# A change to a kernel

A Trainium2 kernel in raw Bass. Each change is traced through the code before it is run; then its result is given, and at the end why.

## The inputs

From the reference program:

~~~python
D_MODEL = 1024
BATCH = 1
SEQ = 512
DEPTH = 2
DEC_BATCH = 8
DEC_SEQ = 8
PAST_LEN = 2048
PAGE_SIZE = 128
N_A_LAYERS = DEPTH // 2
N_B_LAYERS = DEPTH - N_A_LAYERS
A_EXPAND = 128
A_HEADS = D_MODEL // A_EXPAND
A_DK = A_EXPAND
A_DV = D_MODEL // A_HEADS
A_CHUNK = 64
B_HEADS = 16
B_HEAD_DIM = D_MODEL // B_HEADS
Q_BLOCK = 128
D_FF = ((8 * D_MODEL // 3 + 255) // 256) * 256
RMS_EPS = 1e-6
MASK_VALUE = -1e30
MIN_F = 1e-30
kernel_name = 'hgrn2_fox_yoco_step'
F32 = jnp.float32
_drawn_inputs = setup_inputs
def setup_inputs(seed: int = 0) -> dict:
    key = jax.random.key(seed)
    ks = jax.random.split(key, 24)
    n_pages = PAST_LEN // PAGE_SIZE
    n_used = DEC_BATCH * n_pages
    n_pool = (5 * n_used + 3) // 4
    res = (2 * DEPTH) ** -0.5
    sd = D_MODEL ** -0.5
    def nrm(k, shape, s):
        return s * jax.random.normal(k, shape, F32)
    def gain(k, shape):
        return 1.0 + 0.05 * jax.random.normal(k, shape, F32)
    page_table = jax.random.permutation(ks[6], n_pool)[:n_used].reshape(DEC_BATCH, n_pages).astype(jnp.int32)
    return {
        'x_prompt': nrm(ks[0], (BATCH, SEQ, D_MODEL), 1.0),
        'x_sample': nrm(ks[1], (DEC_BATCH, DEC_SEQ, D_MODEL), 1.0),
        'state_hgrn': nrm(ks[2], (N_A_LAYERS, DEC_BATCH, A_HEADS, A_DK, A_DV), 0.5),
        'cache_k': nrm(ks[3], (n_pool, PAGE_SIZE, B_HEADS, B_HEAD_DIM), 1.0),
        'cache_v': nrm(ks[4], (n_pool, PAGE_SIZE, B_HEADS, B_HEAD_DIM), 1.0),
        'cache_logf': jax.nn.log_sigmoid(3.0 + jax.random.normal(ks[5], (n_pool, PAGE_SIZE, B_HEADS), F32)),
        'page_table': page_table,
        'a_norm': gain(ks[7], (N_A_LAYERS, D_MODEL)),
        'a_w_in': nrm(ks[8], (N_A_LAYERS, D_MODEL, 2 * A_HEADS * A_DK + 2 * A_HEADS * A_DV), sd),
        'a_lb': nrm(ks[9], (N_A_LAYERS, A_HEADS * A_DK), 0.5),
        'a_onorm': gain(ks[10], (N_A_LAYERS, A_DV)),
        'a_w_out': nrm(ks[11], (N_A_LAYERS, A_HEADS * A_DV, D_MODEL), sd * res),
        'kv_norm': gain(ks[12], (D_MODEL,)),
        'w_kvf': nrm(ks[13], (D_MODEL, 2 * B_HEADS * B_HEAD_DIM + B_HEADS), sd),
        'b_f': 3.0 + nrm(ks[14], (B_HEADS,), 0.1),
        'k_norm': gain(ks[15], (B_HEAD_DIM,)),
        'b_norm': gain(ks[16], (N_B_LAYERS, D_MODEL)),
        'b_wq': nrm(ks[17], (N_B_LAYERS, D_MODEL, B_HEADS * B_HEAD_DIM), sd),
        'q_norm': gain(ks[18], (N_B_LAYERS, B_HEAD_DIM)),
        'b_wo': nrm(ks[19], (N_B_LAYERS, B_HEADS * B_HEAD_DIM, D_MODEL), sd * res),
        'ffn_norm': gain(ks[20], (DEPTH, D_MODEL)),
        'w_gate_up': nrm(ks[21], (DEPTH, D_MODEL, 2 * D_FF), sd),
        'w_down': nrm(ks[22], (DEPTH, D_FF, D_MODEL), (D_FF ** -0.5) * res),
    }
def setup_inputs(seed=0):
    import zlib
    import numpy as np
    out = dict(_drawn_inputs(seed))
    spreads = {}
    factors = {'cache_logf': 2.934, 'a_onorm': 3.198, 'b_norm': 8.0, 'q_norm': 8.0}
    for name, (base, spread) in spreads.items():
        noise = np.random.default_rng([zlib.crc32(name.encode()), seed]).standard_normal(out[name].shape)
        drawn = base * np.exp(spread * noise) if base else spread * noise
        out[name] = __import__('jax').numpy.asarray(drawn.astype(out[name].dtype))
    for name, factor in factors.items():
        out[name] = (out[name] * factor).astype(out[name].dtype)
    return out
~~~

## The kernel

This version passes the check below. Parts that the changes do not touch are left out, as marked.

~~~python
from contextlib import ExitStack
import numpy as np
import concourse.bass as bass
from concourse import mybir
F32 = mybir.dt.float32
F32R = mybir.dt.float32r
I32 = mybir.dt.int32
ACT = mybir.ActivationFunctionType
ALU = mybir.AluOpType
AX = mybir.AxisListType
P = 128
D = 1024
KD = D // P
# ... lines 14 to 16 left out
T = SEQ + NS
# ... lines 18 to 91 left out
class FirstNorm:
    def __init__(self, k, st, gain, room):
        self.k, self.gain = k, gain
        flat, late = k.xT[:].rearrange("p k n -> p (k n)"), k.fh_plain[:, 2 * KD * T:2 * KD * T + 2 * D]
        late = late.rearrange("p (c f n) -> p c f n", c=2, f=KD)
        kept = flat[:, KD * T - 2 * D:].rearrange("p (f c n) -> p c f n", f=KD, c=2)
# ... lines 98 to 101 left out
        self.gainrow, self.junk = room[0:1, 0:D], room[:, D:3 * D].rearrange("p (a f n) -> p a f n", a=2, f=KD)
# ... lines 103 to 107 left out
        self.one, self.warm = room[0:1, 3 * D:3 * D + P], room[0:1, 3 * D + P:3 * D + P + 1]
# ... lines 109 to 212 left out
        bank = self.raw_bank(f)
# ... lines 214 to 228 left out
def hgrn_layer(k, gain, next_weights):
    nc, ps = k.nc, k.ps
    names = ("high", "low", "used", "evicted", "squashed", "floored", "keyed", "ones", "prefix", "suffix", "early", "late", "decayed", "even",
             "turned", "scored", "rowed", "keyrows", "picked", "attended", "placed", "masked", "read", "state", "advanced",
             "output", "squared", "meant", "logged", "rstd", "gain", "gated", "yhigh", "ylow", "consts", "sloaded", "pstored", "stored",
# ... lines 234 to 238 left out
    Q, F, V, G = range(UNITS)
# ... lines 240 to 243 left out
    with ExitStack() as st:
# ... lines 245 to 258 left out
        S, s0 = sb("S", [P, 4, P]), sb("s0", [P, NB, P])
# ... lines 260 to 269 left out
        xh, xl = k.fh[:, 0:KD, :], k.fh[:, KD:2 * KD, :]
# ... lines 271 to 274 left out
        with nc.Block() as block:
# ... lines 276 to 316 left out
            def _(pe):
# ... lines 318 to 337 left out
                def scores(h):
# ... lines 339 to 343 left out
                    if h > 0:
                        if turns[h] == 6:
                            pe.wait_ge(e["logged"], h)
# ... lines 347 to 407 left out
                def means(h):
                    pe.wait_ge(e["squared"], h + 1)
                    pe.wait_ge(e["advanced"], h + 1)
                    if h == H - 1:
                        pe.wait_ge(e["logged"], h)
# ... lines 413 to 454 left out
            def _(act):
# ... lines 456 to 508 left out
                def head_rstd(h):
                    rs = outs[h][1]
                    act.wait_ge(e["meant"], h + 1)
                    act.activation(halves(rs[:]), ps[:, 6:8, 0:HALF], ACT.Ln, bias=k.eps[:, 0:1]).then_inc(e["logged"], 1)
                    act.wait_ge(e["logged"], h + 1)
# ... lines 514 to 585 left out
            def _(dve):
                STEPS = LEVELS + 1
# ... lines 588 to 721 left out
class PastDecay:
# ... lines 723 to 739 left out
    def room(self, st, x_at):
        k = self.k
        flat = k.xT[:].rearrange("p k n -> p (k n)")
        self.gathered, self.neg = flat[:, 0:PAST], flat[:, PAST:2 * PAST]
# ... lines 744 to 757 left out
    def store_rows(self, sp):
        sp.wait_ge(self.high, 4)
        sp.wait_ge(self.low, 4)
        for part in range(2):
            sp.dma_start(self.k.neg_decay[:, part], self.parts[:, part].bitcast(F32)).then_inc(self.stored, 16)
# ... lines 763 to 865 left out
class Pages:
    HOMES = 13
    EARLY, IN_STREAM = 7, 4
    LAG = 20
    STEPS = NB * PAGES // 2
# ... lines 871 to 893 left out
    def load(self, sp, l, number=None):
        which, m = self.order[l]
        if number is None:
# ... lines 897 to 902 left out
def attention(k, kf, qf, vrows, oT, past, pages, row_stored, room):
    nc, ps = k.nc, k.ps
    e = {n: k.sem("at_" + n) for n in (
        "const", "fixed", "selected", "filled", "scored", "saved", "mx", "max", "exp", "sum", "inv", "queries", "tailed",
        "vnew", "mixed", "om", "newrows", "headed", "cleared")}
    u = {n: k.sem("pa_" + n) for n in (
        "const", "rounded", "ones", "qhigh", "khigh", "qlow", "klow", "rows", "scored", "max", "exp", "inv", "scaled", "mixed", "done")}
# ... lines 910 to 933 left out
    def enter_units(n):
        if unit_pair(n - 1) is not None:
# ... lines 936 to 995 left out
    vn, ptt, headrow = room[:, 0:D], room[:, D:D + P], room[0:2 * BH, D + P:D + 2 * P]
    pages.add([far[:, 0, :], far[:, 1, :], vrows[:, 4, :]])
    assert len(pages.homes) == pages.HOMES
    sample = lambda flat: flat.rearrange("p (j n) -> p j n", j=KD)[:, :, SEQ:T]
# ... lines 1000 to 1011 left out
    with nc.Block() as block:
        @block.sync
        def _(sp):
            AHEAD = pages.HOMES // 4 + 2
            def page(l):
                number = pages.number(sp, l)
                if l >= pages.HOMES:
# ... lines 1019 to 1021 left out
                    else:
                        sp.wait_ge(e["mixed"], m + 1)
# ... lines 1024 to 1031 left out
            def new_values(c):
                if c >= 1:
                    sp.wait_ge(e["mixed"], c * PAGES)
# ... lines 1035 to 1053 left out
            for part in range(2):
                sp.dma_start(rown[part * BH:(part + 1) * BH].bitcast(F32), k.neg_new[part].rearrange("(b r) n -> r b n", r=BH)
# ... lines 1056 to 1064 left out
            for n in range(LAST + AHEAD):
                b = (n - AHEAD + 1) // SEQ_STEPS + 1
                if (n - AHEAD + 1) % SEQ_STEPS == 0 and 2 <= b < NB:
                    row(b)
                j = (n - AHEAD - 3 - FIRST_UNIT) // PAIR_STEPS + 1
                if (n - AHEAD - 3 - FIRST_UNIT) % PAIR_STEPS == 0 and 1 <= j < KD:
                    unit_rows(j)
                for c in range(NB):
                    if n == (mixed_last[c - 1] + AHEAD if c else AHEAD):
# ... lines 1074 to 1080 left out
        def _(pe):
# ... lines 1082 to 1142 left out
            def mix(m):
# ... lines 1144 to 1159 left out
                mm.then_inc(e["mixed"], 1)
# ... lines 1161 to 1193 left out
            def unit_mix(t):
# ... lines 1195 to 1203 left out
                mm.then_inc(u["mixed"], 1)
            for n in range(LAST + 1):
# ... lines 1206 to 1209 left out
                if turned is not None and n < KSTEPS:
# ... lines 1211 to 1222 left out
                if t is not None:
                    unit_score(2 * t)
                    unit_score(2 * t + 1)
                if turned is not None and n >= KSTEPS:
# ... lines 1227 to 1232 left out
                if turned is not None:
# ... lines 1234 to 1237 left out
        def _(act):
# ... lines 1239 to 1262 left out
            def probability(c, g):
                n = ring["prob", c, g]
                act.wait_ge(e["filled"], n + 1)
                if c > 0:
                    act.wait_ge(e["mixed"], (c - 1) * PAGES + 4 * g + 4)
# ... lines 1268 to 1287 left out
            def unit_copy(w):
                n, x = width(w), ring["unit", w]
                act.wait_ge(e["filled"], x + 1)
                if w >= 2:
                    act.wait_ge(u["mixed"], w // 2)
                act.activation(upt[:, 0, 0:n], ring_bank(x)[:, 0:n], ACT.Copy).then_inc(copied["act"], 1)
            def output(j):
                act.wait_ge(u["mixed"], 4 * j + 4)
                act.activation(oT[:, j * T:j * T + SEQ], ps[:, OUT_BANK, :], ACT.Copy).then_inc(u["done"], 1)
            act.wait_ge(past.shifted, 128)
            for n in range(LAST + 1):
# ... lines 1299 to 1310 left out
                if turned is not None and n < KSTEPS:
# ... lines 1312 to 1316 left out
                if n >= KSTEPS:
# ... lines 1318 to 1320 left out
                    if turned is not None:
                        unit_copy(2 * turned)
                if t is not None:
# ... lines 1324 to 1345 left out
        def _(pool):
            raw, high, low = (r[:, 0:KD, :] for r in k.ring)
            pool.memset(room[:, 0:D + P], 0.0).then_inc(e["cleared"], 1)
# ... lines 1349 to 1370 left out
        def _(dve):
# ... lines 1372 to 1402 left out
            def probability(c, g):
                n = ring["prob", c, g]
                dve.wait_ge(e["filled"], n + 1)
                if c > 0:
                    dve.wait_ge(e["mixed"], (c - 1) * PAGES + 4 * g + 4)
                dve.tensor_copy(pp[:, 4 * g:4 * g + 4, :], ring_bank(n).rearrange("p (a n) -> p a n", a=4)
                                ).then_inc(copied["dve"], 1)
            def new_probabilities(c):
                n = ring["new", c]
                dve.wait_ge(e["filled"], n + 1)
                if c > 0:
                    dve.wait_ge(e["mixed"], c * PAGES)
# ... lines 1415 to 1424 left out
            def outputs(c):
                dve.wait_ge(e["inv"], c + 1)
                dve.wait_ge(e["mixed"], (c + 1) * PAGES)
# ... lines 1428 to 1449 left out
            def unit_copy(w):
                n, x = width(w), ring["unit", w]
                dve.wait_ge(e["filled"], x + 1)
                if w >= 2:
                    dve.wait_ge(u["mixed"], w // 2)
# ... lines 1455 to 1459 left out
            for n in range(LAST + 1):
# ... lines 1461 to 1471 left out
                if turned is not None and n < KSTEPS:
# ... lines 1473 to 1483 left out
                if turned is not None and n >= KSTEPS:
                    unit_copy(2 * turned + 1)
                if t is not None:
# ... lines 1487 to 1490 left out
                if t is not None:
# ... lines 1492 to 1500 left out
class Split:
    def __init__(self, k, oT, high, low):
        self.k, self.o, self.high, self.low = k, oT[:].rearrange("p (k n) -> p k n", n=T), high, low
        self.rounded, self.rest = k.sem("sr_high"), k.sem("sr_low")
# ... lines 1505 to 1507 left out
    def vector(self, dve):
        for f in range(KD):
            dve.wait_ge(self.rounded, f + 1)
            dve.tensor_tensor(self.low[:, f, :], self.o[:, f, :], self.high[:, f, :].bitcast(F32), ALU.subtract).then_inc(self.rest, 1)
A22, A11, S1, S3, A12, S2, S4 = range(7)
def fast_products():
    return ((A11, 0, 0), (S1, 1, 2), (S2, 4, 0), (A12, 2, 1), (S3, 5, 0), (S4, 3, 2), (A22, 6, 0))
def trunk(k, name, gains, layer, w_first, split=None, heads=None, ready=0, begun=0, small=None, spilled=False):
    nc, ps, gain = k.nc, k.ps, gains[f"ffn{layer}"]
    e = {n: k.sem(f"{name}_{n}") for n in (
        "weighed", "high", "low", "used", "freed", "streamed", "squared", "added", "summed", "logged", "rstd", "xhigh", "xlow",
        "gated", "silu", "scaled", "product", "parthigh", "partlow", "poollow", "multiplied", "taken", "snapped", "gained", "crossed",
        "combhigh", "comblow", "hhigh", "hlow", "folded")}
    loaded = [k.sem(f"{name}_loaded{s}") for s in range(2)]
    fetched, later = ([k.sem(f"{name}_{n}{s}") for s in range(2)] for n in ("fetched", "later"))
    summed_up = [k.sem(f"{name}_sums{s}") for s in range(2)]
    restored = [k.sem(f"{name}_restored{f}") for f in range(KD)] if spilled else []
    chunks = [(0, 4), (4, 10), (10, 16), (16, KF)]
    C = len(chunks)
    ROWS = KD // 2
    UNITS = [("o", f) for f in range(KD)]
    for c, (first, end) in enumerate(chunks):
        UNITS += [("g", i) for i in range(first + (1 if c else 0), end)]
        if c < C - 1:
            UNITS += [("g", end)]
        UNITS += [("d", c, j) for j in range(ROWS)]
    TAIL = len(UNITS)
    if heads:
        UNITS += [("f", 0)] + [(g, j) for g in "qkv" for j in range(KD)]
    N = len(UNITS)
    sources = {"o": (w_first, 0), "f": (k.w["w_kvf"], 2 * D), "q": (k.w["b_wq"][0], 0), "k": (k.w["w_kvf"], 0), "v": (k.w["w_kvf"], D)}
    sh, sl = k.fh[:, 0:KD, :], k.fh[:, KD:2 * KD, :]
    def kind(n):
        return UNITS[n][0] if 0 <= n < N else ""
    def width(n):
        return BH if kind(n) == "f" else P
    def plain(n):
        return n if n < KD else KD + n - TAIL
    def bank(n):
        return 2 * (plain(n) % 2)
    PRODUCTS = fast_products()
    fast = list(range(KD, TAIL))
# ... lines 1550 to 1556 stand in the diff
        return kind(n) == "d" and kind(n - 1) == "g" and chunk_of[UNITS[n - 1][1]] == UNITS[n][1]
    def downs(n):
        order = ((A11, 0, 0), (A12, 0, 1), (S1, 1, 0), (A22, 1, 1))
        return [order[x] for x in ((0, 2, 1, 3) if own(n) else (0, 1, 2, 3))]
    def block_at(n, pos):
        return PRODUCTS[pos][0] if kind(n) == "g" else downs(n)[pos][0]
    def steps(n):
        return len(PRODUCTS) if kind(n) == "g" else 4
    def closing(n, tile):
        return max(pos for pos in range(4) if downs(n)[pos][1] == tile)
    step_at = [(n - KD, pos) for n in fast for pos in range(steps(n))]
    STEPS = len(step_at)
    base = [step_at.index((m, 0)) for m in range(F)] + [STEPS]
    by_pool = [0]
    for m, _ in step_at:
        by_pool.append(by_pool[-1] + (kind(KD + m) == "d"))
    def fetches(m):
        return 16 * 4 * (m // 2 + 1)
    def gates_before(m, parity=None):
        return sum(kind(KD + x) == "g" and parity in (None, x % 2) for x in range(m + 1))
    def place(m, pos):
        return ps[:, BANKS[m % 2][PRODUCTS[pos][2]], 0:HALF]
    def pairs_of(n):
        if kind(n) == "g":
            return list(range(KD // 2))
        first, end = chunks[UNITS[n][1]]
        return list(range(first // 2, end // 2))
    def out_banks(n, tile):
        return DOWN_BANKS[tile][(n - KD) % 2]
    def mixed(n):
        return UNITS[n - 1][1] if kind(n - 1) == "g" else None
    take, snap = {}, {}
    for n in fast:
        m = n - KD
        if mixed(n) is not None:
            take[m - 1, 6] = len(take)
        if kind(n) == "d":
            for tile in sorted(range(2), key=lambda x: closing(n, x)):
                take[m, closing(n, tile)] = len(take)
            continue
        for pos in (4, 5):
            take[m, pos] = len(take)
        for pos in range(3):
            snap[m, pos] = len(snap)
    def last_take(m):
        return take[m, 6 if kind(KD + m) == "g" else 3]
    def wait_low(eng, s):
        if by_pool[s]:
            eng.wait_ge(e["poollow"], by_pool[s])
        if s > by_pool[s]:
            eng.wait_ge(e["partlow"], s - by_pool[s])
    def combined(t):
        return 3 * (t // 2) + t % 2
    def crossings(t):
        return 4 * (t // 2) + t % 2
    with ExitStack() as st:
        sb = lambda n, shape, dt=F32: k.sb(st, f"{name}_{n}", shape, dt)
        wraw, wh, wl = k.ring
        flat = lambda ap: ap.rearrange("p k n -> p (k n)")
        rings = [flat(wraw[:])] + [flat(r[:]) for r in k.ring_plain]
        if small is None:
            small = sb("small", [P, 7 * T])
            up = k.fh_plain[:, 21 * T:22 * T]
        else:
            up = small[:, 7 * T:8 * T]
        gate = ps[:, 4:6, 0:HALF]
        kept = small[:, 0:2 * T].rearrange("p (s a n) -> p s a n", s=2, a=2)
        sq, up = small[:, 0:2 * T].rearrange("p (a n) -> p a n", a=2), up.rearrange("p (a n) -> p a n", a=2)
        even = small[:, 2 * T:2 * T + 3 * HALF].rearrange("p (b n) -> p b n", b=3)
        odd = small[:, 2 * T + 3 * HALF:6 * T].rearrange("p (b n) -> p b n", b=5)
        rstd = small[:, 6 * T:7 * T]
        if heads:
            heads.room(st, nc.alloc_sbuf_tensor_at("ai_parts", [P, 4, T], F32R, offset=nc.sbuf_base - 4 * 7 * T))
            heads.past.room(st, k.xT_at)
        else:
            turned, copied, stored, ended = (k.sem("y_" + n) for n in ("turned", "copied", "stored", "ended"))
            rows = [r[:, 0:5 * SEQ].rearrange("p (c n) -> p c n", c=5) for r in (k.xh_plain, k.xl_plain)]
# ... lines 1634 to 1640 stand in the diff
            return most, more
        def combination(t, part, b):
            most, more = blocks_of(part)
            return most[:, b, t // 2, :] if b < 4 else more[:, b - 4, t // 2, :]
        def combinations(t, part, group):
            most, more = blocks_of(part)
            return (most[:, 0:2, t // 2, :], more[:, 0:3, t // 2, :], most[:, 2:4, t // 2, :])[group]
        def hidden(i, part):
            return k.fh[:, part * HRING + i % HRING, :]
        def entered(i):
            return (odd if i % 2 else even)[:, 0:2, :]
        def source(group):
            return (even[:, 0:3:2, :], odd[:, 2:5, :], odd[:, 0:2, :])[group]
        def groups(t):
            return (1, 2) if t % 2 else (0,)
        def part(tile, n):
            first = plain(n) % 2 * KD
            return tile[:, first:first + KD, 0:width(n)]
        def out(n):
            return ps[0:width(n), bank(n):bank(n) + 2, 0:HALF]
        def operand(m, which, count=1):
            w = len(pairs_of(KD + m)) * P
            tile = (4 * which if which < A12 else {A12: 16, S2: 38, S4: 60}[which]) if m % 2 == 0 else 22 + 4 * which + (6 if which >= A12 else 0)
            r, at = divmod(tile, KF)
            ap = rings[r][:, at * P:(at + 4 * count) * P].rearrange("p (x n) -> p x n", x=count)[:, :, 0:w]
            return ap if count > 1 else ap[:, 0, :].rearrange("p (q n) -> p q n", n=P)
        def slot(s, part):
            return slots[part][s % SLOTS][:, 0:len(pairs_of(KD + step_at[s][0])) * P].rearrange("p (q n) -> p q n", n=P)
        def mean_bank(r):
            return 4 if r else 6
        def turned_bank(f):
            return 0 if f == KD - 1 else 4
        with nc.Block() as block:
            @block.sync
            def _(sp):
                def load(n):
                    if n < ready:
                        return
                    w, first = sources[kind(n)]
                    i = UNITS[n][1]
                    if n >= TAIL and plain(n) < KD + 2:
                        wait_low(sp, base[F - 1])
                    elif n >= 2:
                        sp.wait_ge(e["low"], plain(n) - 1)
                    sp.dma_start(part(wraw, n), w.rearrange("(k p) n -> p k n", p=P)[:, :, first + i * P:first + i * P + width(n)]
                                 ).then_inc(loaded[plain(n) % 2], 16)
                def fetch(n):
# ... lines 1688 to 1692 left out
                    else:
                        wait_low(sp, base[m - 1])
# ... lines 1695 to 1724 left out
                        sp.wait_ge(copied, end)
                        sp.dma_start(y_prompt[:, :, cols], rows[first // 4][:, 0:4, at]).then_inc(stored, 16)
                        sp.dma_start(y_sample[:, cols], rows[first // 4][0:NS, 4, at]).then_inc(stored, 16)
                    sp.wait_ge(ended, 1)
                    sp.dma_start(y_sample[:, D - P:D], rows[1][0:NS, 4, SEQ - P:SEQ]).then_inc(stored, 16)
                    sp.wait_ge(stored, 96)
            @block.tensor
            def _(pe):
                def mean(r):
                    pe.wait_ge(e["added"], (KD - 1) * (r + 1))
                    if r > 0:
                        pe.wait_ge(e["product"], KF)
                    for a in range(2):
                        mm = pe.matmul(ps[:, mean_bank(r) + a, 0:HALF], k.mean[:], rstd[:, a * HALF:(a + 1) * HALF], start=True, stop=True)
                    mm.then_inc(e["summed"], 1)
                def unit(n):
                    if plain(n) >= 2:
                        pe.wait_ge(e["freed"], plain(n) - 1)
                    if TAIL <= n < TAIL + 2:
                        pe.wait_ge(e["taken"], last_take(F - 2 + n - TAIL) + 1)
                    pe.wait_ge(e["low"], plain(n) + 1)
                    high, low = (sh, sl) if kind(n) == "o" else (k.xh, k.xl)
                    first = plain(n) % 2 * KD
                    for t in range(begun if n == 0 else 0, KD):
                        if split and n == 0:
                            pe.wait_ge(split.rest, t + 1)
                        if n == TAIL:
                            pe.wait_ge(e["xlow"], t + 1)
                            if t == 5:
                                mean(1)
                        for i, (wt, ap) in enumerate(((wh, high), (wh, low), (wl, high))):
                            for a in range(2):
                                mm = pe.matmul(ps[0:width(n), bank(n) + a, 0:HALF], wt[:, first + t, 0:width(n)],
                                               ap[:, t, a * HALF:(a + 1) * HALF], start=t == 0 and i == 0, stop=t == KD - 1 and i == 2)
                    mm.then_inc(e["used"], 1)
                def banks_ready(n, pos):
                    m = n - KD
                    if pos == 0:
                        if m >= 2:
                            pe.wait_ge(e["taken"], last_take(m - 2) + 1)
                        else:
# ... lines 1766 to 1771 stand in the diff
                        return
                    if kind(n - 1) == "d" and pos == (0 if m % 2 else 1):
                        pe.wait_ge(e["taken"], last_take(m - 1) + 1)
                    if pos in (2, 4, 5):
                        pe.wait_ge(e["snapped"], snap[m, {2: 0, 4: 2, 5: 1}[pos]] + 1)
                    if pos == 6:
                        pe.wait_ge(e["taken"], take[m, 4] + 1)
                def block_ready(n, pos):
                    s = base[n - KD] + pos
                    if kind(n) == "d":
                        pe.wait_ge(e["poollow"], by_pool[s + 1])
                    else:
                        pe.wait_ge(e["partlow"], s + 1 - by_pool[s + 1])
                    return [slots[i][s % SLOTS] for i in range(2)]
                def product(n, pos):
                    m, pairs = n - KD, pairs_of(n)
                    _, b, _ = PRODUCTS[pos]
                    banks_ready(n, pos)
                    high, low = block_ready(n, pos)
                    for t, q in enumerate(pairs):
                        if m == 0:
                            pe.wait_ge(e["comblow"], combined(2 * q) + (1 if b < 2 else 2 if b >= 4 else 3))
                        at = slice(t * P, (t + 1) * P)
                        for i, (wt, part) in enumerate(((high, 0), (high, 1), (low, 0))):
                            mm = pe.matmul(place(m, pos), wt[:, at], combination(2 * q, part, b), start=pos in (0, 1, 3) and t == 0 and i == 0,
                                           stop=t == len(pairs) - 1 and i == 2, skip_group_check=True)
                    mm.then_inc(e["multiplied"], 1)
                def down(n, pos):
                    pairs = pairs_of(n)
                    _, tile, x = downs(n)[pos]
                    opens = pos == min(y for y in range(4) if downs(n)[y][1] == tile)
                    closes = pos == closing(n, tile)
                    banks_ready(n, pos)
                    high, low = block_ready(n, pos)
                    first = out_banks(n, tile)
                    for t, q in enumerate(pairs):
                        i = 2 * q + x
                        if UNITS[n][2] == 0:
                            pe.wait_ge(e["hlow"], i + 1)
                        at = slice(t * P, (t + 1) * P)
                        for y, (wt, part) in enumerate(((high, 0), (high, 1), (low, 0))):
                            for a in range(2):
                                mm = pe.matmul(ps[:, first + a, 0:HALF], wt[:, at], hidden(i, part)[:, a * HALF:(a + 1) * HALF],
# ... lines 1815 to 1826 left out
                for n in range(N):
                    if n not in fast:
                        unit(n)
                    else:
                        for pos in range(steps(n)):
# ... lines 1832 to 1845 left out
            def _(act):
                def round_weights(n):
# ... lines 1848 to 1850 left out
                        act.sem_inc(e["high"], 1)
                        return
                    if n >= TAIL:
                        act.wait_ge(e["weighed"], n - TAIL + 1)
                    else:
                        act.wait_ge(loaded[n % 2], (n - ready) // 2 * 16 + 16)
                    if n == TAIL:
                        wait_low(act, STEPS)
                    elif n != TAIL + 1 and n >= 2:
                        act.wait_ge(e["used"], plain(n) - 1)
                    act.activation(part(wh, n), part(wraw, n), ACT.Copy).then_inc(e["high"], 1)
                def round_part(s):
                    if s >= STEPS:
                        return
                    m, pos = step_at[s]
                    which = block_at(KD + m, pos)
                    if s >= SLOTS:
                        act.wait_ge(e["multiplied"], s - SLOTS + 1)
                    if pos == 0:
                        act.wait_ge(fetched[m % 2], fetches(m))
                    if kind(KD + m) == "g":
                        gates = gates_before(m)
                        if which == A12:
                            act.wait_ge(later[m % 2], 16 * gates_before(m, m % 2))
                        if which in (S1, S3):
                            act.wait_ge(summed_up[m % 2], 16 * gates_before(m, m % 2))
                        if which in (S2, S4):
                            act.wait_ge(e["folded"], 2 * gates - (1 if which == S2 else 0))
                    act.activation(slot(s, 0), operand(m, which), ACT.Copy).then_inc(e["parthigh"], 1)
                def round_combinations(t):
                    act.wait_ge(e["crossed"], crossings(t) + (3 if t % 2 else 1))
                    for g in groups(t):
                        act.activation(combinations(t, 0, g), source(g), ACT.Copy).then_inc(e["combhigh"], 1)
                def round_hidden(i):
                    act.wait_ge(e["product"], i + 1)
                    if i >= HRING:
                        act.wait_ge(e["multiplied"], base[unit_at["d", chunk_of[i - HRING], ROWS - 1] - KD + 1])
                    act.activation(halves(hidden(i, 0)), entered(i), ACT.Copy).then_inc(e["hhigh"], 1)
                def stream(f):
                    act.wait_ge(e["streamed"], f + 1)
                    if f % 2 == 0 and f > 0:
# ... lines 1892 to 1899 stand in the diff
                        act.wait_ge(e["product"], KF)
                    if f % KD == 0:
                        act.activation(rstd[:], k.xT[:, 0, :], ACT.Square).then_inc(e["squared"], 1)
                        return
                    if f % KD >= 3 or f > KD:
                        act.wait_ge(e["added"], f // KD * (KD - 1) + max(f % KD - 2, 0))
                    act.activation(sq[:, f % 2, :], k.xT[:, f % KD, :], ACT.Square).then_inc(e["squared"], 1)
                def finished(n):
                    j = UNITS[n][2]
                    for a in range(2):
                        act.wait_ge(e["taken"], take[n - KD, closing(n, a)] + 1)
                        act.activation(k.xh[:, 2 * j + a, :], k.xT[:, 2 * j + a, :], ACT.Copy).then_inc(e["xhigh"], 1)
                    for a in range(2):
                        square(KD + 2 * j + a)
                def root(r):
                    act.wait_ge(e["summed"], r + 1)
                    act.activation(halves(rstd[:]), ps[:, mean_bank(r):mean_bank(r) + 2, 0:HALF], ACT.Ln, scale=1.0 / KD, bias=k.eps[:, 0:1]).then_inc(e["logged"], 1)
                    act.wait_ge(e["logged"], r + 1)
                    act.activation(rstd[:], rstd[:], ACT.Exp, scale=-0.5).then_inc(e["rstd"], 1)
                def snapshot(n, pos):
                    m, i = n - KD, UNITS[n][1]
                    dst = (kept[:, i % 2, 0, :], up[:, i % 2, :], kept[:, i % 2, 1, :])[pos]
                    if i > 1:
                        act.wait_ge(e["product"], i - 1)
                    elif pos == 0:
                        act.wait_ge(e["added"], KD - 1)
                    act.wait_ge(e["multiplied"], base[m] + pos + 1)
                    act.activation(dst, place(m, pos), ACT.Copy).then_inc(e["snapped"], 1)
                def silu(i):
                    act.wait_ge(e["gated"], i + 1)
                    act.activation(gate, gate, ACT.Silu).then_inc(e["silu"], 1)
                def copy_out(f):
                    act.wait_ge(turned, f + 1)
                    cols = slice(f % 4 * P, (f % 4 + 1) * P)
                    mm = act.activation(rows[f // 4][:, 0:4, cols], ps[:, turned_bank(f), :].rearrange("p (c n) -> p c n", c=4), ACT.Copy)
                    if f == KD - 1:
                        mm.then_inc(copied, 1)
                        act.wait_ge(copied, KD)
                        act.dma_start(k.out["y_prompt"].rearrange("b (c p) d -> p (b c) d", p=P)[:, :, D - P:D], rows[1][:, 0:4, cols]
                                      ).then_inc(stored, 16)
                        return
# ... lines 1941 to 1945 left out
                for n in range(N):
                    if kind(n) == "o":
# ... lines 1948 to 1952 left out
                        if n == KD - 1:
                            for s in range(1, AHEAD):
                                round_part(s)
                    elif n in fast:
                        for pos in range(steps(n)):
                            if kind(n) == "g" and pos < 3:
                                snapshot(n, pos)
                            round_part(base[n - KD] + pos + AHEAD)
                            if pos == 0 and mixed(n) is not None:
                                round_hidden(mixed(n))
# ... lines 1963 to 1987 left out
            def _(pool):
# ... lines 1989 to 1994 left out
                def low_block(n, pos):
                    s = base[n - KD] + pos
# ... lines 1997 to 2001 left out
                for n in range(N):
# ... lines 2003 to 2017 left out
                    pool.tensor_tensor(part(wl, n), part(wraw, n), part(wh, n).bitcast(F32), ALU.subtract).then_inc(e["low"], 1)
# ... lines 2019 to 2021 left out
            def _(dve):
                def weigh(n):
# ... lines 2024 to 2027 left out
                    dve.tensor_tensor(part(wraw, n), part(wraw, n), rows[:].unsqueeze(2).broadcast_to([P, KD, width(n)]), ALU.mult
                                      ).then_inc(e["weighed"], 1)
                def low_part(s):
                    if s >= STEPS or kind(KD + step_at[s][0]) == "d":
                        return
                    m, pos = step_at[s]
                    dve.wait_ge(e["parthigh"], s + 1)
                    dve.tensor_tensor(slot(s, 1), operand(m, PRODUCTS[pos][0]), slot(s, 0).bitcast(F32), ALU.subtract).then_inc(e["partlow"], 1)
                def fold(n, which):
                    if kind(n) != "g":
                        return
                    m = n - KD
                    if which == S2:
                        dve.wait_ge(summed_up[m % 2], 16 * gates_before(m, m % 2))
                        if m >= 2:
                            wait_low(dve, base[m - 1])
                    else:
                        dve.wait_ge(later[m % 2], 16 * gates_before(m, m % 2))
                        dve.wait_ge(e["folded"], 2 * gates_before(m) - 1)
                    dve.tensor_tensor(operand(m, which), operand(m, S1 if which == S2 else A12), operand(m, A11 if which == S2 else S2), ALU.add
                                      ).then_inc(e["folded"], 1)
# ... lines 2049 to 2071 left out
                def low_hidden(i):
                    dve.wait_ge(e["hhigh"], i + 1)
                    dve.tensor_tensor(halves(hidden(i, 1)), entered(i), halves(hidden(i, 0)).bitcast(F32), ALU.subtract).then_inc(e["hlow"], 1)
# ... lines 2075 to 2082 left out
                def residual(n, tile):
# ... lines 2084 to 2088 left out
                    dve.wait_ge(e["multiplied"], base[m] + pos + 1)
                    dve.tensor_tensor(x, x, ps[:, first:first + 2, 0:HALF], ALU.subtract).then_inc(e["taken"], 1)
                def second_up(n):
                    m, i = n - KD, UNITS[n][1]
                    dve.wait_ge(e["snapped"], snap[m, 1] + 1)
                    dve.wait_ge(e["multiplied"], base[m] + 5)
                    dve.tensor_tensor(up[:, i % 2, :], up[:, i % 2, :], place(m, 4), ALU.add).then_inc(e["taken"], 1)
                def gates(n):
                    m, i = n - KD, UNITS[n][1]
                    dve.wait_ge(e["snapped"], snap[m, 2] + 1)
                    dve.wait_ge(e["multiplied"], base[m] + 6)
                    if i > 0:
                        dve.wait_ge(e["scaled"], i)
                    dve.tensor_tensor(gate, kept[:, i % 2], ps[:, BANKS[m % 2][1]:BANKS[m % 2][1] + 2, 0:HALF], ALU.add).then_inc(e["taken"], 1)
                def gated(n):
                    m, i = n - KD, UNITS[n][1]
                    dve.wait_ge(e["taken"], take[m, 5] + 1)
                    if i == 0:
                        dve.wait_ge(e["rstd"], 1)
                    dve.tensor_tensor(gate, gate, halves(rstd[:]), ALU.mult).then_inc(e["gated"], 1)
                def scale_gate(i):
                    dve.wait_ge(e["silu"], i + 1)
                    dve.tensor_tensor(kept[:, i % 2], gate, halves(rstd[:]), ALU.mult).then_inc(e["scaled"], 1)
                def multiply(i, m):
                    dst = entered(i)
                    dve.wait_ge(e["scaled"], i + 1)
                    if i < 2:
                        dve.wait_ge(e["comblow"], combined(KD))
                    else:
                        dve.wait_ge(e["hlow"], i - 1)
                    dve.wait_ge(e["multiplied"], base[m + 1])
                    dve.tensor_tensor(dst[:, 0, :], kept[:, i % 2, 0, :], place(m, 6), ALU.mult).then_inc(e["taken"], 1)
                    dve.tensor_tensor(dst[:, 1, :], kept[:, i % 2, 1, :], up[:, i % 2, :], ALU.mult).then_inc(e["product"], 1)
                if split:
                    split.vector(dve)
                for n in range(N):
                    if kind(n) == "o":
                        if n == KD - 1:
                            low_part(0)
                        add(n)
                        cross(n)
                        for g in range(len(groups(n))):
                            low_combinations(n, g)
                        if n > 0:
                            accumulate(n)
# ... lines 2134 to 2142 stand in the diff
                                for tile in range(2):
                                    if pos == closing(n, tile):
                                        residual(n, tile)
                            elif pos == 4:
                                second_up(n)
                            elif pos == 5:
                                gates(n)
# ... lines 2150 to 2162 stand in the diff
                                        accumulate(KD + f)
                            if n == TAIL - 1 and pos in (1, 3):
                                weigh(TAIL + (pos - 1) // 2)
                            if kind(n) == "g" and pos == 6:
                                scale_gate(UNITS[n][1])
                        if heads and n == TAIL - 1:
                            for f in (KD - 2, KD - 1):
                                low(f)
                            for f in (KD - 2, KD - 1):
                                accumulate(KD + f)
                    else:
                        weigh(n + 2)
                        if n == TAIL:
                            dve.wait_ge(e["rstd"], 2)
                        heads.copy_out(dve, n - TAIL, out(n), rstd, e["used"], plain(n) + 1, e["freed"])
                        heads.vector(dve, n - TAIL)
                if heads:
                    for n in range(N, N + 3):
                        heads.vector(dve, n - TAIL)
                else:
                    dve.wait_ge(turned, KD)
                    dve.tensor_copy(rows[1][0:NS, 4, SEQ - P:SEQ], ps[0:NS, turned_bank(KD - 1) + 1, 0:P]).then_inc(ended, 1)
class AttentionInputs:
    def __init__(self, k, row_stored, past, pages):
        self.k, self.row_stored, self.past, self.pages = k, row_stored, past, pages
        fh, fl = k.fh_plain, k.fl_plain
        self.kf, self.qf = fh[:, 0:KD * T], fh[:, KD * T:2 * KD * T]
        self.vrows, self.krows = (fl[:, i * 5 * D:(i + 1) * 5 * D].rearrange("p (c n) -> p c n", c=5) for i in range(2))
        self.sq = fh[:, 2 * KD * T:2 * KD * T + 4 * T].rearrange("p (a n) -> p a n", a=4)
        self.z, self.v = fh[0:BH, 2 * KD * T + 4 * T:2 * KD * T + 5 * T], fl[:, 10 * D:10 * D + 2 * T].rearrange("p (a n) -> p a n", a=2)
        self.raw = fl[:, 10 * D + 2 * T:10 * D + 4 * T].rearrange("p (a n) -> p a n", a=2)
        self.ab, self.lf = self.v[0:BH, 0, :], self.v[0:BH, 1, :]
        self.c4 = k.fl[:].rearrange("p k n -> p (k n)")[0:BH, 5 * D:5 * D + 4 * SEQ].rearrange("p (s n) -> p s n", s=4)
        self.units = [("f", 0)] + [(g, j) for g in "qkv" for j in range(KD)]
        self.first_value, self.group = 1 + 2 * KD, 4
    def room(self, st, parts):
        k = self.k
        self.sqh, self.sql = parts[:, 0:2, :], parts[:, 2:4, :]
        self.e = {n: k.sem("ai_" + n) for n in (
            "copied", "vcopied", "squared", "summed", "logged", "rstd", "scaled", "keysturned", "keyrows", "valturned", "valrows",
            "consts", "ones", "averaged", "sqhigh", "sqlow", "fz", "fbias", "fabs", "fexp", "fln", "flog", "fturned", "frows", "fcum", "fc", "fstored", "cstored")}
# ... lines 2204 to 2210 left out
    def flat(self, n):
        which, j = self.units[n]
        return (self.qf if which == "q" else self.kf)[:, j * T:(j + 1) * T]
# ... lines 2214 to 2286 left out
    def tensor(self, pe, n):
        k, e, ps = self.k, self.e, self.k.ps
# ... lines 2289 to 2292 left out
        if self.head(n - 1):
            g = n - 2
            pe.wait_ge(e["sqlow"], g + 1)
            if g > 0:
                pe.wait_ge(e["logged"], g)
            else:
                pe.wait_ge(e["averaged"], 1)
            for i, part in enumerate((self.sqh, self.sql)):
                for a in range(2):
                    mm = pe.matmul(ps[:, 4 + a, 0:HALF], self.average[:], part[:, g % 2, a * HALF:(a + 1) * HALF],
# ... lines 2303 to 2337 left out
        if 0 <= j < KD:
# ... lines 2339 to 2343 left out
            else:
                pe.wait_ge(e["logged"], 2 * KD)
            turn(self.flat(1 + KD + j), self.key_bank(j), e["keysturned"])
    def scalar(self, act, n):
        k, e, ps, sq, c4 = self.k, self.e, self.k.ps, self.sq, self.c4
# ... lines 2349 to 2358 left out
        if self.head(n - 1):
# ... lines 2360 to 2363 left out
            act.activation(halves(sq[:, g % self.group, :]), ps[:, 4:6, 0:HALF], ACT.Ln, bias=k.eps[:, 0:1]).then_inc(e["logged"], 1)
            if g % self.group == self.group - 1:
                act.wait_ge(e["logged"], g + 1)
                for i in range(self.group):
                    act.activation(sq[:, i, :], sq[:, i, :], ACT.Exp, scale=-0.5).then_inc(e["rstd"], 1)
        if self.head(n):
# ... lines 2370 to 2373 left out
            act.activation(self.raw[:, g % 2, :], self.flat(n), ACT.Square).then_inc(e["squared"], 1)
# ... lines 2375 to 2395 left out
    def copy_out(self, dve, n, out, rstd, used, count, freed):
# ... lines 2397 to 2407 left out
        else:
            dve.tensor_tensor(halves(self.flat(n)), out, halves(rstd[:]), ALU.mult).then_inc(e["copied"], 1)
            dve.wait_ge(e["copied"], n)
        dve.sem_inc(freed, 1)
    def vector(self, dve, n):
        k, e, ps, c4 = self.k, self.e, self.k.ps, self.c4
# ... lines 2414 to 2433 left out
        if self.head(last) and (last - 1) % self.group == self.group - 1:
            for i in range(last - self.group + 1, last + 1):
                gain = k.qn8 if self.units[i][0] == "q" else k.kn
                dve.wait_ge(e["rstd"], i)
                dve.scalar_tensor_tensor(self.flat(i), self.flat(i), gain[:, 0:1], self.sq[:, (i - 1) % self.group, :], ALU.mult, ALU.mult
# ... lines 2439 to 2457 left out
def program(nc, a, outs):
    with ExitStack() as stack:
# ... lines 2460 to 2463 left out
        k.ps = stack.enter_context(nc.psum_tensor("ps", [P, 8, 512], F32))
# ... lines 2465 to 2491 left out
        blocks = lambda flat, n: [flat[:, i * D:(i + 1) * D] for i in range(n)]
        with ExitStack() as wide:
            k.fh, k.fh_plain = k.both(wide, "f_h", [P, KF, T])
# ... lines 2495 to 2515 left out
        with ExitStack() as wide:
            k.fh = k.sb(wide, "f2_h", [P, KF, T], F32R)
# ... lines 2518 to 2522 left out
            trunk(k, "t1", gains, 1, a["b_wo"][0], split=Split(k, oT, k.fh[:, 0:KD, :], k.fh[:, KD:2 * KD, :]), ready=2, small=small, spilled=True)
# ... lines 2524 to 2539 left out
~~~

## The check

Each version is built for the chip and then run in the instruction-level simulator with its race detector on. The run must end, and the outputs must be finite and agree with the reference within bounds. A version can fail by a data race, a semaphore race, a deadlock, NaN or inf, wrong values, a read of memory that it has not written, or a refusal by the build. The simulator fills memory that was never written with NaN and refuses most reads of bytes that still belong to an earlier tile.

## Change 1, to the kernel above

~~~diff
--- before.py
+++ after.py
@@ -1550,7 +1550,7 @@
     F = len(fast)
     BANKS = ((0, 1, 2), (3, 6, 7))
     DOWN_BANKS = ((0, 6), (2, 2))
-    SLOTS, AHEAD, HRING = 5, 3, 8
+    SLOTS, AHEAD, LEAD, HRING = 7, 5, 4, 8
     chunk_of = {i: c for c, (first, end) in enumerate(chunks) for i in range(first, end)}
     unit_at = {u: n for n, u in enumerate(UNITS)}
     def own(n):
@@ -1634,7 +1634,9 @@
         flat_l = flat(k.fl[:])
         XQ = KD // 2
         rest = 2 * 3 * XQ * HALF
-        slots = [[flat_l[:, rest + (part * SLOTS + s) * 4 * P:rest + (part * SLOTS + s + 1) * 4 * P] for s in range(SLOTS)] for part in range(2)]
+        room = [flat_l[:, rest + i * 4 * P:rest + (i + 1) * 4 * P] for i in range(10)]
+        room += [flat(k.fh[:])[:, 2 * HRING * T + i * 4 * P:2 * HRING * T + (i + 1) * 4 * P] for i in range(4)]
+        slots = [room[part::2] for part in range(2)]
         def blocks_of(part):
             most = flat((k.xh, k.xl)[part][:]).rearrange("p (b q n) -> p b q n", b=4, q=XQ)
             more = flat_l[:, part * 3 * XQ * HALF:(part + 1) * 3 * XQ * HALF].rearrange("p (b q n) -> p b q n", b=3, q=XQ)
@@ -1766,6 +1768,8 @@
                             pe.wait_ge(e["freed"], KD - 1 + m)
                     if m == 0 and pos == 1:
                         pe.wait_ge(e["freed"], KD)
+                    if m == 1 and pos == 1:
+                        pe.wait_ge(e["logged"], 1)
                     if kind(n) == "d":
                         if pos == min(x for x in range(4) if downs(n)[x][1] == 1):
                             pe.wait_ge(e["taken"], last_take(m - 1) + 1)
@@ -1892,8 +1896,8 @@
                         act.wait_ge(e["comblow"], combined(f))
                     act.activation((odd if f % 2 else even)[:, 0:2, :], halves(k.xT[:, f, :]), ACT.Copy, scale=gain[:, f:f + 1]
                                    ).then_inc(e["gained"], 1)
+                    round_combinations(f)
                     square(f)
-                    round_combinations(f)
                 def square(f):
                     if f == KD:
                         act.wait_ge(e["scaled"], KF)
@@ -2134,9 +2138,14 @@
                         if n == KD - 1:
                             low_part(1)
                             fold(KD, S2)
+                            low_part(2)
+                            low_part(3)
+                            fold(KD, S4)
                     elif n in fast:
                         last = heads and n > TAIL - ROWS
                         for pos in range(steps(n)):
+                            if pos == steps(n) - 3:
+                                fold(n + 1, S2)
                             if pos == 0 and mixed(n) is not None:
                                 multiply(mixed(n), n - 1 - KD)
                             if kind(n) == "d":
@@ -2150,13 +2159,11 @@
                                 gated(n)
                             if last and pos in (1, 2):
                                 low(2 * UNITS[n][2] - 3 + pos)
-                            low_part(base[n - KD] + pos + 2)
-                            if pos == 1:
-                                fold(n, S4)
-                                if mixed(n) is not None:
-                                    low_hidden(mixed(n))
-                            if pos == steps(n) - 2:
-                                fold(n + 1, S2)
+                            low_part(base[n - KD] + pos + LEAD)
+                            if pos == 1 and mixed(n) is not None:
+                                low_hidden(mixed(n))
+                            if pos == steps(n) - 1:
+                                fold(n + 1, S4)
                             if last and pos == 3:
                                 for f in (2 * UNITS[n][2] - 2, 2 * UNITS[n][2] - 1):
                                     if f > 0:
~~~

### Trace

1. The diff, hunk by hunk:
 - `SLOTS, AHEAD, LEAD, HRING = 7, 5, 4, 8`: more rounded weight slots and a longer lead for ACT and DVE.
 - `room`: ten 512-column slots in `k.fl`, four in `k.fh` from `2 * HRING * T`; `slots = [room[part::2] ...]`.
 - PE `banks_ready`: a new wait on `logged` 1 at m = 1, pos 1 (PSUM banks 6 and 7).
 - ACT `stream`: `round_combinations(f)` moves ahead of `square(f)`.
 - DVE before the fast loop: `low_part(2)`, `low_part(3)` and `fold(KD, S4)` are added; `fold(n + 1, S2)` moves to `steps(n) - 3`.
 - DVE in the loop: `low_part` uses `LEAD`; `fold(n + 1, S4)` is at the last pos, replacing `fold(n, S4)` at pos 1.

2. Space. D_FF = 2816, so KF = 22; T = 576, HALF = 288. `rest` = 2·3·4·288 = 6912. The old slots took 2·5·512 = 5120 columns, 6912 to 12032; the ten new ones take the same. The fh slots run from 16·576 = 9216 to 11264, within 22·576 = 12672. `room[0::2]` and `room[1::2]` give seven each, so `s % 7` is in bounds. Both tensors have fp32-sized elements and are sliced as the old slots were.

3. Who else owns fh 9216..11264? `sh`, `sl` and `hidden` end at 16·T = 9216. `up` in the first trunk starts at 21·T = 12096; in t1 it is in `small`. `FirstNorm` uses `late` over exactly this range, but in an earlier phase. Heads put `sq` at 9216..11520 and `z` at 11520..12096. `sq` is written by ACT's Ln for the head units, from PE's banks 4 and 5 after matmuls issued behind the last down product. The Trainium skill says matmuls complete in program order, so the PE reads of slots 5 and 6 are over. The low writes there were awaited by PE in `block_ready`. This closes on PE's order, given ACT's wait for those matmuls, which is in a left-out line. Other users of `past` or `oT` are in left-out lines.

4. Slot reuse. `round_part(s)` waits `multiplied >= s - 6`, which is the completion of step s - 7, the previous owner. At s = 7 this is 1; at s = 12 it is 6. `low_part` waits `parthigh >= s + 1`, so its slot is free too. ACT at step x rounds x + 5 and needs `multiplied` x - 1, never a future product. No cycle arises here.

5. Start of the fast stream. PRODUCTS order is A11, S1, S2, A12, S3, S4, A22. ACT rounds 1 to 4 at n = 7. S2 needs `folded` 1: DVE does `low_part(1)` and `fold(KD, S2)`, then lows 2 and 3, needing `parthigh` 4, within ACT's 1..4. `fold(KD, S4)` waits `later[0]` and `folded` 1, giving `folded` 2. ACT at m = 0, pos 0 rounds s = 5 (S4) and waits 2·1 = 2. Satisfied. How SP orders `later` is left out, but ACT's rounding of A12 needs it as well.

6. Middle trip, m = 0 to 1. DVE at pos p does low p + 4, needing ACT's pos p - 1. ACT at pos 2 rounds 7, at pos 3 rounds 8 (S1), at pos 4 rounds 9 (S2), needing `folded` 3. DVE folds S2 of m = 1 at the start of pos 4, before any wait on round 9, whose low part is at pos 5. Folded 4 comes at DVE pos 6 after low 10; ACT needs it at s = 12, pos 0 of m = 1. No cycle.

7. Down units, four steps. `steps(n) - 3` = 1, so fold S2 precedes ACT's round of base[m+1] + 2, which is at ACT pos 1. DVE's `wait_low(dve, base[m])` asks for lows of earlier units only, all rounded by then. Fold S4 at pos 3 precedes ACT's base[m+1] + 5 at next pos 0. In an own unit the PE needs the odd `hlow` at pos 2; DVE issues `low_hidden` at pos 1, and ACT's round of base + 5 is at pos 0, ahead of `round_hidden`. The waits resolve. At n = TAIL - 1 `fold` returns, since `kind(n + 1)` is not "g".

8. Do the earlier folds overwrite live bytes? Even units keep S2 at tiles 38..41 and S4 at 60..63, ring index 16 to 19, outside the 16 tiles that "o" units use. So the m = 0 folds before unit 7 ends are safe. Odd units keep S2 at 48..51 and S4 at 52..55, ring 2 index 4..7 and 8..11, used by units 6 and 7 as low weights. Fold S2 of m = 1 follows `low_part(7)`, whose ACT round followed a snapshot that waited `multiplied` 3; so PE has left unit 7. S4 comes later still. For later m, the S2 fold's `wait_low` on base[m - 1] covers all readers of the same-parity unit, and S4 follows on the same engine with a wait on `folded`.

9. Fold inputs and fetches. S4 reads A12 after `later[m % 2]` and S2 after `folded >= 2*gates - 1`. For m = 1 the latter is 3, met by its S2 fold. SP's `fetch(m + 2)` waits all lows of unit m, which include S4's low, reachable only after the fold. No write meets the fold's reads.

10. Moved square. ACT now waits `crossed` before squaring. Per unit, DVE runs add, cross, low combinations, then `accumulate`; the printed waits in the low work concern `combhigh`, which ACT gives before the square. `square(f)` for f >= 3 waits `added` f - 2, from earlier DVE trips. `square` reads xT only, so its order against `even`/`odd` is immaterial. No cycle.

11. PSUM. A later last square delays mean and root. Mean 0 occupies banks 6 and 7, and root's Ln reads them. m = 0 uses banks 0..2. m = 1, pos 0 uses bank 3; pos 1 has index 2, bank 7; pos 3 uses bank 6. Could PE write bank 7 under ACT's Ln? The new wait on `logged` 1 is completion of that Ln and covers pos 3 too. Could it hang? `gated` at i = 0 needs `rstd` 1 and so root 0 belongs with m = 0; ACT's rounds there need at most `multiplied` 5 (s = 11), below PE's stop at 8. The line issuing root is left out.

12. Forecast. No fault is found. The riskiest access is the new fh slots under ACT's later `sq`, closed by PE order and the `summed` chain; next is bank 7, closed by `pe.wait_ge(e["logged"], 1)`. Residual doubt lies in the left-out SP and Pool ordering for sums and `later`. A pass is expected.

Verdict before the run: it passes the check (chance of passing: 82 in 100).

### Result

The version passed the check. It also gave the right result on a Trainium2 chip.

## Why change 1 passed

A near version failed with a data race:

~~~text
PsumBankConflict: PSUM bank conflict (core 0): PE WRITE(ps) and the earlier Activation READ(ps) both use PSUM bank 7, partitions 0-31, and nothing orders them: the earlier instruction is Activation instruction #284 and engine PE is only synchronized with Activation instructions through #282.
Prior Instruction I-10853 : ACT Activation wait:S[t0_summed]>=1 out=[dt.float32@t0_small_set+3456:[[4032, 128], [1, 576]]] in=[dt.float32@ps_set+3072:[[4096, 128], [512, 2], [1, 288]], dt.float32@eps_set:[[1, 128], [1, 1]], 0.125, 0] func=ActivationFunctionType.Ln  update:S[t0_logged]++1
[cut]
~~~

From that version to this one:

~~~diff
--- before.py
+++ after.py
@@ -1769,4 +1769,6 @@
                     if m == 0 and pos == 1:
                         pe.wait_ge(e["freed"], KD)
+                    if m == 1 and pos == 1:
+                        pe.wait_ge(e["logged"], 1)
                     if kind(n) == "d":
                         if pos == min(x for x in range(4) if downs(n)[x][1] == 1):
~~~

The easiest break is in PSUM. In `root`, ACT's Ln reads `mean_bank(0)`, banks 6 and 7. The second fast unit (m = 1) uses `BANKS[1]` = (3, 6, 7), so its pos 0 writes bank 3 and its pos 1, `(S1, 1, 2)`, writes bank 7.

The passing version puts `pe.wait_ge(e["logged"], 1)` before that product. The Ln raises `logged` when it completes. The same wait covers bank 6, which the unit writes at pos 3.

The near version lacks only these two lines. Its message names a PE write and the earlier Activation #284 on bank 7. That Activation is the Ln that updates `t0_logged`, and PE was synchronized only through #282.

The likely reason is the longer lead. PE learns of ACT's progress through `partlow`, which follows `parthigh`. Step 8 is m = 1, pos 1. With `AHEAD` 3 ACT rounded it at fast step 5; with 5 it rounds it at step 3, so that chain no longer reaches the Ln. The line that issues `root` is left out, so its exact place is inferred.

The wait closes no cycle on the printed waits: PE has issued 8 products by then, while ACT's rounds in m = 0 need at most `multiplied` 5 and its snapshots 3.

The rule comes from the message, and the Trainium skill's PSUM page agrees: two engines on one bank and quadrant must be ordered.

The trace in hindsight. The forecast was right. Step 11 decided it: it found bank 7 under ACT's Ln, tied it to the added wait on `logged`, and checked for a hang with counts that recompute (5 against 8). One clause of step 10 is false: it cites "the printed waits in the low work" on `combhigh`, but the body of `low_combinations` is left out and no printed wait names `combhigh`. 

Steps 3, 5, 9, 10, 11 and 12 leaned in part on left-out lines: other users of the fh range, the sync engine's ordering for `later`, the waits in `low_combinations`, and where `root` is issued. The simulator pass settles those doubts for the checker, and the separate chip run gave the right result. Step 12 ranked the fh slots above bank 7 as the riskiest access. The near run shows that bank 7 does race without its wait; no run shows the fh slots failing.

To carry over. When rounding ahead is lengthened between engines, check each PSUM bank reuse that had been ordered only through the rounding semaphores: an earlier round no longer vouches for a later ACT read of that bank, so look for a wait on the read's own semaphore.
